# A change to a kernel

A Trainium2 kernel in Tile for eight cores. Each change is traced through the code before it is run; then its result is given, and at the end why.

## The inputs

From the reference program:

~~~python
D_MODEL = 2048
BATCH = 1
SEQ = 512
DEPTH = 1
EPS = 1e-6
D_MIX = 2 * D_MODEL
CONV_K = 4
CHUNK = 128
SSD_WIDTH = D_MIX // 2
SSD_HEAD_DIM = 64
SSD_HEADS = SSD_WIDTH // SSD_HEAD_DIM
SSD_GROUPS = 8
SSD_STATE = 128
SSD_XBC = SSD_WIDTH + 2 * SSD_GROUPS * SSD_STATE
LRU_WIDTH = D_MIX // 4
LRU_BLOCKS = 16
LRU_BLOCK = LRU_WIDTH // LRU_BLOCKS
LRU_C = 8.0
MLSTM_WIDTH = D_MIX // 4
MLSTM_HEADS = 4
MLSTM_HEAD_DIM = MLSTM_WIDTH // MLSTM_HEADS
MLSTM_QKV_BLOCK = 4
MLSTM_NBLK = MLSTM_WIDTH // MLSTM_QKV_BLOCK
MLSTM_KSCALE = MLSTM_HEAD_DIM ** -0.5
D_FF = ((8 * D_MODEL + 3 * 256 - 1) // (3 * 256)) * 256
IN_SIZES = (SSD_WIDTH, SSD_XBC, SSD_HEADS, LRU_WIDTH, LRU_WIDTH, MLSTM_WIDTH, MLSTM_WIDTH)
D_IN = sum(IN_SIZES)
IN_SPLITS = [sum(IN_SIZES[:i + 1]) for i in range(len(IN_SIZES) - 1)]
kernel_name = "hymba_ssd_rglru_mlstm_hybrid"
_first_inputs = setup_float32
_narrow_inputs = setup_float32
~~~

The reference program's inputs, by name, type and shape, before any split over the cores:

~~~text
x: bfloat16 [1, 512, 2048]
norm1_w: bfloat16 [1, 2048]
w_in: bfloat16 [1, 2048, 10272]
ssd_conv_w: bfloat16 [1, 4, 4096]
ssd_conv_b: bfloat16 [1, 4096]
ssd_dt_bias: bfloat16 [1, 32]
ssd_a_log: bfloat16 [1, 32]
ssd_d: bfloat16 [1, 32]
ssd_norm_w: bfloat16 [1, 2048]
lru_conv_w: bfloat16 [1, 4, 1024]
lru_conv_b: bfloat16 [1, 1024]
lru_w_a: bfloat16 [1, 16, 64, 64]
lru_b_a: bfloat16 [1, 1024]
lru_w_x: bfloat16 [1, 16, 64, 64]
lru_b_x: bfloat16 [1, 1024]
lru_lambda: bfloat16 [1, 1024]
ml_conv_w: bfloat16 [1, 4, 1024]
ml_conv_b: bfloat16 [1, 1024]
ml_w_q: bfloat16 [1, 256, 4, 4]
ml_w_k: bfloat16 [1, 256, 4, 4]
ml_w_v: bfloat16 [1, 256, 4, 4]
ml_w_if: bfloat16 [1, 3072, 8]
ml_b_if: bfloat16 [1, 8]
ml_norm_w: bfloat16 [1, 1024]
w_out: bfloat16 [1, 4096, 2048]
norm2_w: bfloat16 [1, 2048]
w_gate_up: bfloat16 [1, 2048, 11264]
w_down: bfloat16 [1, 5632, 2048]
norm_f_w: bfloat16 [2048]
~~~

## The kernel

This version passes the check below.

~~~python
import numpy as np
from concourse import mybir
import concourse.bass as bass
BF = mybir.dt.bfloat16
F32 = mybir.dt.float32
AF = mybir.ActivationFunctionType
ALU = mybir.AluOpType
AX = mybir.AxisListType
ALL = [list(range(8))]
C8 = ("core_a", "core_b", "hbm")
EPS = 1e-6
def input_shard_spec():
    return {
        "x": (None, C8, None),
        "w_out": (None, None, C8),
        "w_down": (None, None, C8),
        "lru_conv_w": (None, None, C8),
        "lru_conv_b": (None, C8),
        "lru_w_a": (None, C8, None, None),
        "lru_w_x": (None, C8, None, None),
        "lru_b_a": (None, C8),
        "lru_b_x": (None, C8),
        "lru_lambda": (None, C8),
        "norm2_w": (None, C8),
        "ssd_dt_bias": (None, C8),
        "ssd_a_log": (None, C8),
        "ssd_d": (None, C8),
        "ssd_norm_w": (None, C8),
        "norm_f_w": (C8,),
        "ml_norm_w": (None, C8),
    }
def kernel(tc, ins, outs):
    nc = tc.nc
    out = outs[0]
    V, S, G, T = nc.vector, nc.scalar, nc.gpsimd, nc.tensor
    I = {k: v for k, v in ins.items()}
    x = I["x"][0]
    w_in = I["w_in"][0].rearrange("(k p) n -> p k n", p=128)
    w_gu = I["w_gate_up"][0].rearrange("(k p) n -> p k n", p=128)
    from contextlib import ExitStack
    es = ExitStack()
    pool = es.enter_context(tc.tile_pool(name="main", bufs=1))
    pp = es.enter_context(tc.tile_pool(name="psum", bufs=8, space=bass.MemoryType.PSUM))
    mes = ExitStack()
    mix = mes.enter_context(tc.tile_pool(name="mix", bufs=1))
    def ps():
        return pp.tile([128, 512], F32, name="ps", tag="ps")
    def psb():
        return pp.tile([128, 1024], BF, name="psb", tag="ps")
    def new(shape, dt, name, tag=None):
        return pool.tile(shape, dt, name=name, tag=tag or name)
    def mnew(shape, dt, name, tag=None, bufs=None):
        return mix.tile(shape, dt, name=name, tag=tag or name, bufs=bufs)
    def t512(dt, name):
        return mix.tile([128, 512], F32, name=name, tag="f", bufs=8)
    def fslot(name):
        return mix.tile([128, 512], F32, name=name, tag="f", bufs=8)
    def bslot(name):
        return mix.tile([128, 512], BF, name=name, tag="b", bufs=6)
    def after(dma, ins):
        tc.add_manual_dep(dma.ins, ins.ins.name, mybir.DependencyInfo(mybir.DependencyClass.Sync, mybir.DependencyReason.DATA), reason="pace")
    ident = new([128, 128], BF, "ident")
    G.memset(ident[:], 1.0)
    G.affine_select(out=ident[:], in_=ident[:], pattern=[[1, 128]], compare_op=ALU.is_equal, fill=0.0, base=0, channel_multiplier=-1)
    onesb = new([128, 128], BF, "onesb")
    V.memset(onesb[:], 1.0)
    onesf = new([128, 128], F32, "onesf")
    V.memset(onesf[:], 1.0)
    mexp = new([128, 4], F32, "mexp")
    G.memset(mexp[:], -0.5)
    warm = new([128, 2], F32, "warm")
    V.memset(warm[:], 0.0)
    S.activation(warm[:, 1:2], warm[:, 0:1], AF.Exp)
    x64 = new([64, 2048], BF, "x64", tag="wil")
    xs64 = new([64, 2048], BF, "xs64", tag="BIG2")
    nc.sync.dma_start(out=x64[:], in_=x)
    pid = nc.sync.partition_id()
    wdtp = new([128, 16, 32], BF, "wdtp", tag="xoT")
    nstg = new([16, 128], BF, "nstg")
    S.dma_start(out=nstg[:], in_=I["norm1_w"][0].rearrange("(k p) -> k p", p=128))
    S.dma_start(out=wdtp[:], in_=w_in[:, :, 6144:6176])
    wi1 = new([128, 16, 704], BF, "wi1", tag="BIG1")
    xoA = new([64, 8, 256], BF, "xoA", tag="BIG3")
    def ldw(dst, src, mul, n, ks=slice(0, 16)):
        return nc.sync.dma_start(out=dst, in_=w_in[:, ks, bass.ds(pid * mul + src, n)])
    p1 = (pid // 2) * 2 + 1 - pid % 2
    mlc, ssc, mlb, ssb = I["ml_conv_w"][0], I["ssd_conv_w"][0], I["ml_conv_b"], I["ssd_conv_b"]
    D = nc.sync.dma_start
    stg0 = new([16, 128], BF, "stg0")
    ldw(wi1[:, :, 0:128], 8224, 128, 128)
    D(out=stg0[0:4, :], in_=mlc[:, bass.ds(pid * 128, 128)])
    nc.sync.dma_start(out=stg0[5:6, :], in_=I["lru_lambda"][:, :])
    D(out=stg0[4:5, :], in_=mlb[:, bass.ds(pid * 128, 128)])
    stg2 = new([16, 128], BF, "stg2")
    stg = new([64, 128], BF, "stg")
    V.memset(stg[:], 0.0)
    def lds(row, n, src):
        D(out=stg[row:row + n, :], in_=src)
    wq4 = mnew([128, 6, 4], BF, "wq4")
    wif = mnew([128, 3, 8], BF, "wif")
    hb = new([128, 16], BF, "hb")
    for n, nm in enumerate(["ml_w_q", "ml_w_k", "ml_w_v"]):
        D(out=wq4[:, n, :], in_=I[nm][0].rearrange("n c d -> (n c) d")[bass.ds(pid * 128, 128), :])
    D(out=wif[:], in_=I["ml_w_if"][0].rearrange("(n c) g -> c n g", n=3)[bass.ds(pid * 128, 128)])
    wgA = new([128, 8, 1408], BF, "wgA")
    wguv = I["w_gate_up"][0].rearrange("(r j p) n -> p j r n", j=2, p=128)
    def ldg(dst, j):
        ds_ = []
        for u in range(2):
            ds_.append(D(out=dst[:, :, 640 * u:640 * u + 640], in_=wguv[:, j, :, bass.ds(pid * 704 + 5632 * u, 640)]))
        for u in range(2):
            ds_.append(D(out=dst[:, :, 1280 + 64 * u:1344 + 64 * u], in_=wguv[:, j, :, bass.ds(pid * 704 + 5632 * u + 640, 64)]))
        return ds_
    cols = new([128, 64], F32, "cols")
    V.memset(cols[:, 16:64], 0.0)
    hcols = new([128, 64], F32, "hcols")
    identf = new([128, 128], F32, "identf")
    def rows3(src):
        hl = pool.tile([128, 64], F32, name="hl", tag="hl", bufs=1)
        hb_ = pool.tile([128, 40], BF, name="hib", tag="hib", bufs=1)
        G.memset(hl[:, 60:64], 0.0)
        V.tensor_copy(hb_[:, 0:20], src)
        V.tensor_copy(hl[:, 0:20], hb_[:, 0:20])
        V.tensor_tensor(hl[:, 40:60], src, hl[:, 0:20], ALU.subtract)
        V.tensor_copy(hb_[:, 20:40], hl[:, 40:60])
        V.tensor_copy(hl[:, 20:40], hb_[:, 20:40])
        V.tensor_tensor(hl[:, 40:60], hl[:, 40:60], hl[:, 20:40], ALU.subtract)
        p = ps()
        T.transpose(p[0:64, 0:128], hl[:], identf[:])
        r = pool.tile([64, 128], BF, name="rows", tag="rows", bufs=1)
        V.tensor_copy(r[:], p[0:64, 0:128])
        return r
    def rowbcb(src, dgt):
        for c in range(4):
            V.tensor_scalar(dgt[:, 128 * c:128 * c + 128], ident[:], src[:, c:c + 1], None, ALU.mult)
        p = ps()
        T.matmul(p[:], onesb[:], dgt[:], start=True, stop=True)
        return p
    xT = new([128, 4, 8, 256], BF, "xT", tag="XT")
    xq = new([128, 4, 256], BF, "xq", tag="hT")
    ssq = new([64, 2], F32, "ssq")
    def xk(k):
        return xT[:, k // 4, :, 64 * (k % 4):64 * (k % 4) + 64]
    PE, DV, AC = mybir.EngineType.PE, mybir.EngineType.DVE, mybir.EngineType.Activation
    rs = new([64, 1], F32, "rs")
    hbf = new([128, 16], F32, "hbf")
    aneg = new([128, 4], F32, "aneg")
    sp = new([128, 8], F32, "sp")
    cw = mnew([128, 16, 128], BF, "cw")
    cwi = {"mx": 0, "xs1": 0, "mxp": 4, "B": 8, "C": 12}
    cwc = {"mx": 60, "mxp": 22, "B": 34, "C": 38, "xs1": 30}
    wbd = mnew([128, 6, 128], BF, "wbd")
    wife = mnew([128, 3, 8, 2], BF, "wife")
    wbt = mnew([128, 6, 128], BF, "wbt")
    hq = mnew([128, 2, 128], BF, "hq")
    gw = mnew([128, 2, 16], BF, "gw")
    def mmk(acc, w, ks):
        for n in ks:
            T.matmul(acc[:].rearrange("p (r t) -> p r t", t=64), w[:, n, :], xk(n), start=(n == 0), stop=(n == 15))
    def diags(name, eng):
        for i in range(4):
            eng.tensor_scalar(cw[:, cwi[name] + i, :], ident[:], cols[:, cwc[name] + i:cwc[name] + i + 1], None, ALU.mult)
    def mkbd(n):
        V.tensor_tensor(wbd[:, n, :].rearrange("p (a b) -> p a b", b=4), bdm[:], wq4[:, n, :].unsqueeze(1).broadcast_to([128, 32, 4]), ALU.mult)
    POOL = mybir.EngineType.Pool
    es2 = ExitStack()
    es2.enter_context(tc.manual_schedule(engines={PE, DV, AC, POOL, mybir.EngineType.SP}))
    V.tensor_copy(identf[:], ident[:])
    def warmup(n):
        p = ps()
        for _ in range(n):
            T.matmul(p[:].rearrange("p (a b) -> p a b", a=4), onesb[:], onesb[:].unsqueeze(1).broadcast_to([128, 4, 128]), start=True, stop=True)
    warmup(7)
    pn1 = psb()
    T.transpose(pn1[:, 0:16], nstg[:], ident[0:16, 0:16])
    pmx = ps()
    mneg = new([128, 128], BF, "mneg")
    G.memset(mneg[:], 0.0)
    G.affine_select(out=mneg[:], in_=mneg[:], pattern=[[1, 128]], compare_op=ALU.is_ge, fill=-1e30, base=0, channel_multiplier=-1)
    bdm = mnew([128, 32, 4], BF, "bdm")
    G.memset(bdm[:], 1.0)
    G.affine_select(out=bdm[:], in_=bdm[:], pattern=[[-4, 32], [0, 4]], compare_op=ALU.is_ge, fill=0.0, base=0, channel_multiplier=1)
    G.affine_select(out=bdm[:], in_=bdm[:], pattern=[[4, 32], [0, 4]], compare_op=ALU.is_ge, fill=0.0, base=3, channel_multiplier=-1)
    upf = new([128, 128], F32, "upf")
    G.affine_select(out=upf[:], in_=onesf[:], pattern=[[1, 128]], compare_op=ALU.is_ge, fill=0.0, base=0, channel_multiplier=-1)
    sel = new([64, 20, 128], BF, "sel")
    sel0 = new([64, 20], BF, "sel0")
    evs = {}
    for nm in ("mx", "B", "C", "xs0", "lx"):
        evs[nm] = mnew([128, 516], BF, "ev" + nm)
        G.memset(evs[nm][:, 0:4], 0.0)
    evs["xs1"] = evs["B"]
    warmup(5)
    PAT = "R p f -> S p R f"
    with tc.collective(replica_groups=ALL, shared_outs=[xT[:]], sems=4) as cc:
        junk = [mnew([64, 1024], BF, "junk", tag="E", bufs=2) for _ in range(2)]
        S.activation(junk[0][:], x64[:, 0:1024], AF.Square, accum_out=ssq[:, 0:1])
        V.scalar_tensor_tensor(junk[1][:], x64[:, 1024:2048], 1.0, x64[:, 1024:2048], ALU.mult, ALU.mult, accum_out=ssq[:, 1:2])
        V.tensor_scalar(ssq[:, 1:2], ssq[:, 1:2], 1.0 / 2048, EPS, ALU.mult, ALU.add)
        S.activation(warm[:, 1:2], warm[:, 0:1], AF.Silu)
        V.scalar_tensor_tensor(rs[:], ssq[:, 0:1], 1.0 / 2048, ssq[:, 1:2], ALU.mult, ALU.add)
        G.tensor_tensor(rs[:], rs[:], mexp[0:64, 0:1], ALU.pow)
        V.tensor_copy(cols[:, 0:16], pn1[:, 0:16])
        def xscale(q):
            V.tensor_scalar(xs64[:, 512 * q:512 * q + 512], x64[:, 512 * q:512 * q + 512], rs[:], None, ALU.mult)
        xscale(0)
        for q in range(4):
            if q < 3:
                xscale(q + 1)
            p = psb()
            for i in range(4):
                T.transpose(p[:, 64 * i:64 * i + 64], xs64[:, 512 * q + 128 * i:512 * q + 128 * i + 128], ident[0:64, 0:64])
            xev = V.tensor_tensor(xq[:, q, :].rearrange("p (i t) -> p i t", i=4), p[:, 0:256].rearrange("p (i t) -> p i t", i=4),
                                  cols[:, 4 * q:4 * q + 4].unsqueeze(2).broadcast_to([128, 4, 64]), ALU.mult)
            n = cc.remote_dma_broadcast_einops(xT[:, q], xq[:, q, :], remote_sem=cc.sems[q], repeat=PAT)
            cc.wait_inc(cc.sems[q], n, acquire=[xT[:, q]])
    D(out=stg0[6:10, :], in_=ssc[:, bass.ds(pid * 128 + 2048, 128)])
    D(out=stg0[10:14, :], in_=ssc[:, bass.ds(pid * 128 + 3072, 128)])
    D(out=stg0[14:15, :], in_=ssb[:, bass.ds(pid * 128 + 2048, 128)])
    D(out=stg0[15:16, :], in_=ssb[:, bass.ds(pid * 128 + 3072, 128)])
    after(ldw(wi1[:, :, 128:256], 4096, 128, 128), xev)
    ldw(wi1[:, :, 256:384], 5120, 128, 128)
    ldw(wi1[:, :, 384:640], 2048, 256, 256)
    bif = I["ml_b_if"]
    ghead = pid // 2
    nc.sync.dma_start(out=hb[:, 0:4], in_=I["ssd_dt_bias"][0:1, :].broadcast_to([128, 4]))
    nc.sync.dma_start(out=hb[:, 4:8], in_=I["ssd_a_log"][0:1, :].broadcast_to([128, 4]))
    D(out=hb[:, 8:9], in_=bif[0:1, bass.ds(ghead, 1)].broadcast_to([128, 1]))
    D(out=hb[:, 9:10], in_=bif[0:1, bass.ds(ghead + 4, 1)].broadcast_to([128, 1]))
    for n, nm in enumerate(["ml_w_q", "ml_w_k", "ml_w_v"]):
        D(out=wq4[:, 3 + n, :], in_=I[nm][0].rearrange("n c d -> (n c) d")[bass.ds(p1 * 128, 128), :])
    lds(22, 4, mlc[:, bass.ds(p1 * 128, 128)])
    lds(47, 1, mlb[:, bass.ds(p1 * 128, 128)])
    lds(26, 4, ssc[:, bass.ds(pid * 256, 128)])
    lds(30, 4, ssc[:, bass.ds(pid * 256 + 128, 128)])
    lds(48, 2, ssb[:, bass.ds(pid * 256, 256)].rearrange("o (h c) -> (o h) c", h=2))
    lwa = mnew([128, 128], BF, "lwa")
    lwx = mnew([128, 128], BF, "lwx")
    G.memset(lwa[:], 0.0)
    G.memset(lwx[:], 0.0)
    warmup(6)
    p = psb()
    T.transpose(p[:, 0:6], stg0[0:6, :], ident[0:6, 0:6])
    V.tensor_copy(cols[:, 60:64], p[:, 0:4])
    V.tensor_copy(cols[:, 59:60], p[:, 4:5])
    V.tensor_copy(cols[:, 55:56], p[:, 5:6])
    diags("mx", V)
    mmk(pmx, wi1[:, :, 0:128], range(0, 4))
    for n in range(3):
        mkbd(n)
    for g in range(2):
        V.tensor_copy(wife[:, :, :, g].rearrange("p n (h r) -> p n h r", r=2),
                      wif[:, :, 4 * g:4 * g + 4].unsqueeze(3).broadcast_to([128, 3, 4, 2]))
    p = psb()
    for n in range(3):
        T.transpose(p[:, 128 * n:128 * n + 128], wbd[:, n, :], ident[:])
    V.tensor_copy(wbt[:, 0:3, :].rearrange("p a b -> p (a b)"), p[:, 0:384])
    mmk(pmx, wi1[:, :, 0:128], range(4, 8))
    p = ps()
    for n in range(2):
        T.matmul(p[:, 0:16], wbt[:, n, :], wife[:, n].rearrange("p a b -> p (a b)"), start=(n == 0), stop=(n == 1))
    T.matmul(p[:, 16:32], wbt[:, 2, :], wife[:, 2].rearrange("p a b -> p (a b)"), start=True, stop=True)
    V.tensor_copy(gw[:].rearrange("p a b -> p (a b)"), p[:, 0:32])
    mmk(pmx, wi1[:, :, 0:128], range(8, 12))
    mmk(pmx, wi1[:, :, 0:128], range(12, 16))
    ptp = psb()
    T.transpose(ptp[:, 0:16], stg0[:], ident[0:16, 0:16])
    mx = evs["mx"]
    V.tensor_copy(mx[:, 4:260], pmx[:, 0:256])
    S.activation(mx[:, 260:516], pmx[:, 256:512], AF.Copy)
    V.tensor_copy(cols[:, 34:42], ptp[:, 6:14])
    V.tensor_copy(cols[:, 50:52], ptp[:, 14:16])
    yall = new([128, 4, 8, 512], BF, "yall", tag="R32")
    mxall = new([128, 8, 516], BF, "mxall", tag="MX")
    gall = new([128, 8, 12], F32, "gall")
    gmine = mnew([128, 8, 12], F32, "gmine")
    G.memset(gmine[:], 0.0)
    def evict(p, nm):
        t = evs[nm]
        if nm in ("B", "C"):
            S.activation(t[:, 4:516], p[:], AF.Copy)
        else:
            V.tensor_copy(t[:, 4:516], p[:])
        return t
    def proj(w):
        p = ps()
        mmk(p, w, range(16))
        return p
    def vconv(src, wc, bc, hw):
        acc = fslot("cacc")
        V.tensor_scalar(acc[:], src[:, 4:516], hw[:, wc + 3:wc + 4], hw[:, bc:bc + 1], ALU.mult, ALU.add)
        for kk in range(3):
            V.scalar_tensor_tensor(acc[:], src[:, 1 + kk:513 + kk], hw[:, wc + kk:wc + kk + 1], acc[:], ALU.mult, ALU.add)
        return acc
    def conv(src, name):
        p = ps()
        for kk in range(4):
            T.matmul(p[:], cw[:, cwi[name] + kk, :], src[:, 1 + kk:513 + kk], start=(kk == 0), stop=(kk == 3))
        return p
    def cumsum(src, n, name):
        pre = new([128, 4 * n], F32, name + "p")
        V.memset(pre[:, 0:n], 0.0)
        V.tensor_copy(pre[:, n:2 * n], src[:, 0:n])
        for c in (2, 3):
            V.tensor_tensor(pre[:, n * c:n * c + n], pre[:, n * c - n:n * c], src[:, n * c - n:n * c], ALU.add)
        p = ps()
        T.matmul(p[:, 0:4 * n], upf[:], src, start=True, stop=False)
        T.matmul(p[:, 0:4 * n], onesf[:], pre[:], start=False, stop=True)
        t = new([128, 4 * n], F32, name)
        V.tensor_copy(t[:], p[:, 0:4 * n])
        return t
    bank = {0: (0, 0), 1: (1, 0), 3: (1, 384), 2: (2, 0)}
    off = {0: 0, 1: 512, 3: 896, 2: 1024}
    spans = [(0, 0, 512), (1, 512, 512), (2, 1024, 256)]
    def scores(lhs, rhs, nk):
        banks = [ps(), ps(), ps()]
        for j in range(4):
            b, o = bank[j]
            w = 512 - 128 * j
            for n in range(nk):
                T.matmul(banks[b][:, o:o + w], lhs(n)[:, 128 * j:128 * j + 128], rhs(n)[:, 128 * j:512], start=(n == 0), stop=(n == nk - 1))
        return banks
    def colsum(dst, src, last):
        for c in range(4):
            T.matmul(dst[:, c:c + 1], src[:, 128 * c:128 * c + 128], onesb[:, 0:1], start=True, stop=True)
    def rpow(src):
        G.tensor_tensor(src, src, mexp[:], ALU.pow)
    with tc.collective(replica_groups=ALL, shared_outs=[mxall[:], gall[:], yall[:], xoA[:]], sems=7) as cc:
        sems = cc.sems
        def ag(dst, src, sem):
            n = cc.remote_dma_broadcast_einops(dst, src, remote_sem=sem, repeat=PAT)
            cc.wait_inc(sem, n, acquire=[dst])
        mc = mnew([128, 2, 512], BF, "mc")
        ag(mxall[:], mx[:], sems[0])
        pcv = conv(mx, "mx")
        S.activation(mc[:, 0, :], pcv[:], AF.Silu, bias=cols[:, 59:60])
        accB = ps()
        diags("B", V)
        diags("C", V)
        mmk(accB, wi1[:, :, 128:256], range(0, 16))
        eB = evict(accB, "B")
        pg = ps()
        for c in range(4):
            T.matmul(pg[:, 16 * c:16 * c + 16], mc[:, 0, 128 * c:128 * c + 128], gw[:, 0, :], start=True, stop=False)
            T.matmul(pg[:, 16 * c:16 * c + 16], mx[:, 4 + 128 * c:132 + 128 * c], gw[:, 1, :], start=False, stop=True)
        pdt = ps()
        for n in range(16):
            T.matmul(pdt[0:64, 0:32], xq[:, n // 4, 64 * (n % 4):64 * (n % 4) + 64], wdtp[:, n, :], start=(n == 0), stop=(n == 15))
        V.tensor_copy(gmine[0:64, :, 8:12], pdt[0:64, 0:32].rearrange("p (s h) -> p s h", s=8))
        gev = V.tensor_copy(gmine[:, :, 0:8].rearrange("p s (c g) -> p c s g", g=2), pg[:, 0:64].rearrange("p (c s g) -> p c s g", c=4, g=2))
        n = cc.remote_dma_broadcast_einops(gall[:], gmine[:], remote_sem=sems[1], rearrange="R p S f -> S p R f")
        cc.wait_inc(sems[1], n, acquire=[gall[:]])
        n = cc.remote_dma_broadcast_einops(xoA[:], x64[:].rearrange("p (s f) -> p s f", s=8), remote_sem=sems[6], rearrange="R p S f -> S p R f")
        cc.wait_inc(sems[6], n, acquire=[xoA[:]])
        V.tensor_tensor(sel0[:], ident[0:64, 0:20], ident[0:64, 20:40], ALU.add)
        V.tensor_tensor(sel0[:], sel0[:], ident[0:64, 40:60], ALU.add)
        G.tensor_copy(sel[:], sel0[:].unsqueeze(2).broadcast_to([64, 20, 128]))
        def ldg_(row, n, src):
            G.dma_start(out=stg2[row:row + n, :], in_=src)
        ldg_(0, 2, I["norm2_w"][0].rearrange("(k p) -> k p", p=128))
        ldg_(2, 4, I["lru_conv_w"][0])
        ldg_(6, 1, I["lru_conv_b"][:, :])
        ldg_(7, 1, I["lru_b_a"][:, :])
        ldg_(8, 1, I["lru_b_x"][:, :])
        ldg_(9, 2, I["ssd_norm_w"][0].rearrange("(k p) -> k p", p=128))
        ldg_(11, 1, I["ml_norm_w"][:, :])
        dtt = new([128, 4, 4], F32, "dtt")
        V.tensor_copy(hbf[:, 0:8], hb[:, 0:8])
        for i in range(2):
            V.tensor_tensor(dtt[64 * i:64 * i + 64], gall[0:64, i::2, 8:12], hbf[0:64, 0:4].unsqueeze(1).broadcast_to([64, 4, 4]), ALU.add)
        accC = ps()
        mmk(accC, wi1[:, :, 256:384], range(0, 4))
        bT = mnew([128, 512], BF, "bT")
        cT = mnew([128, 512], BF, "cT")
        xsT = mnew([128, 2, 512], BF, "xsT")
        S.activation(bT[:], conv(eB, "B")[:], AF.Silu, bias=cols[:, 50:51])
        for n in range(3, 6):
            mkbd(n)
        dts = new([128, 4, 4], F32, "dts")
        S.activation(aneg[:], hb[:, 4:8], AF.Exp)
        S.activation(dts[:], dtt[:], AF.Softplus)
        S.activation(sp[:, 0:1], cols[:, 55:56], AF.Softplus, scale=-1.0)
        V.tensor_copy(hbf[:, 8:10], hb[:, 8:10])
        mxp = mnew([128, 516], BF, "mxp")
        nc.sync.dma_start(out=mxp[:], in_=mxall[:, bass.ds(p1, 1), :].rearrange("p a f -> p (a f)"))
        gs = new([128, 4, 2], F32, "gs")
        gred = V.tensor_reduce(gs[:].rearrange("p c g -> p (c g)"), gall[:, :, 0:8].rearrange("p r f -> p f r"), AX.X, ALU.add)
        wil = new([128, 16, 128], BF, "wil")
        wiz = new([128, 16, 256], BF, "wiz", tag="BIG2")
        wig = new([128, 16, 256], BF, "wig", tag="BIG3")
        after(ldw(wil[:], 7200, 128, 128), gred)
        after(ldw(wiz[:], 0, 256, 256), gred)
        after(ldw(wig[:, :, 0:128], 6176, 128, 128), gred)
        after(ldw(wig[:, :, 128:256], 9248, 128, 128), gred)
        dcolb = new([128, 2], BF, "dcolb")
        for j in range(2):
            for hh in range(2):
                D(out=dcolb[64 * hh:64 * hh + 64, j:j + 1],
                            in_=I["ssd_d"][0:1, 2 * j + hh:2 * j + hh + 1].broadcast_to([64, 1]))
        for b in range(2):
            D(out=lwa[64 * b:64 * b + 64, 64 * b:64 * b + 64], in_=I["lru_w_a"][0, b])
            D(out=lwx[64 * b:64 * b + 64, 64 * b:64 * b + 64], in_=I["lru_w_x"][0, b])
        wfb = new([128, 256], BF, "wfb")
        D(out=wfb[:], in_=I["norm_f_w"].rearrange("(o n) -> o n", o=1).broadcast_to([128, 256]))
        for d in ldg(wgA, 0):
            after(d, gred)
        V.tensor_tensor(gs[:], gs[:], hbf[:, 8:10].unsqueeze(1).broadcast_to([128, 4, 2]), ALU.add)
        dal = new([128, 4, 5], F32, "dal")
        S.activation(dal[:, :, 4:5], gs[:, :, 1:2], AF.Softplus, scale=-1.0)
        mmk(accC, wi1[:, :, 256:384], range(4, 10))
        V.scalar_tensor_tensor(dal[:, :, 0:4], dts[:], -1.0, aneg[:].unsqueeze(1).broadcast_to([128, 4, 4]), ALU.mult, ALU.mult)
        V.tensor_scalar(sp[:, 2:3], sp[:, 0:1], -4.0, None, ALU.mult)
        V.tensor_scalar(sp[:, 3:4], sp[:, 0:1], 4.0, None, ALU.mult)
        mmk(accC, wi1[:, :, 256:384], range(10, 16))
        eC = evict(accC, "C")
        accX = ps()
        mmk(accX, wi1[:, :, 384:512], range(0, 4))
        xoT = new([128, 2, 512], BF, "xoT")
        p = psb()
        for j in range(2):
            for r in range(8):
                T.transpose(p[:, 512 * j + 64 * r:512 * j + 64 * r + 64], xoA[:, r, 128 * j:128 * j + 128], ident[0:64, 0:64])
        S.activation(xoT[:].rearrange("p j t -> p (j t)"), p[:], AF.Copy)
        csl = cumsum(dal[:].rearrange("p c n -> p (c n)"), 5, "cs")[:].rearrange("p (c n) -> p c n", n=5)
        S.activation(cT[:], conv(eC, "C")[:], AF.Silu, bias=cols[:, 51:52])
        cs, nb = csl[:, :, 0:4], csl[:, :, 4]
        ncs = new([128, 16], F32, "ncs")
        mmk(accX, wi1[:, :, 384:512], range(4, 8))
        csam = new([128, 4, 5], F32, "csam")
        V.tensor_copy(csam[:, :, 0:4], cs)
        V.tensor_tensor(csam[:, :, 4], gs[:, :, 0], nb, ALU.add)
        csrows = rows3(csam[:].rearrange("p c n -> p (c n)"))
        V.tensor_scalar(ncs[:].rearrange("p (c h) -> p c h", c=4), cs, -1.0, None, ALU.mult)
        pst_ = psb()
        T.transpose(pst_[:, 0:50], stg[0:50, :], ident[0:50, 0:50])
        V.tensor_copy(cols[:, 22:34], pst_[:, 22:34])
        V.tensor_copy(cols[:, 47:50], pst_[:, 47:50])
        V.tensor_scalar(hcols[:, 26:50], cols[:, 26:50], 0.5, None, ALU.mult)
        diags("mxp", V)
        mmk(accX, wi1[:, :, 384:512], range(8, 10))
        abk = new([128, 4], F32, "abk")
        V.tensor_scalar(abk[:], csam[:, :, 4], float(-np.log(16.0)), None, ALU.add)
        S.activation(mc[:, 1, :], conv(mxp, "mxp")[:], AF.Silu, bias=cols[:, 47:48])
        p = psb()
        for n in range(2):
            T.transpose(p[:, 128 * n:128 * n + 128], wbd[:, 3 + n, :], ident[:])
        V.tensor_copy(wbt[:, 3:5, :].rearrange("p a b -> p (a b)"), p[:, 0:256])
        p = ps()
        for n in range(2):
            T.matmul(p[:, 128 * n:128 * n + 128], wbt[:, 3 * n, :], wbt[:, 3 * n + 1, :], start=True, stop=True)
        V.tensor_copy(hq[:].rearrange("p a b -> p (a b)"), p[:, 0:256])
        mmk(accX, wi1[:, :, 384:512], range(10, 12))
        pa = ps()
        for c in range(4):
            T.matmul(pa[:, 128 * c:128 * c + 128], sel[:, 5 * c + 4, :], csrows[:], start=True, stop=True)
        mxm = mnew([128, 512], F32, "mxm")
        V.tensor_tensor_scan(mxm[:], pa[:], onesb[:, 0:1].broadcast_to([128, 512]), 0.0, ALU.max, ALU.bypass)
        wvc = mnew([128, 2, 256], BF, "wvc")
        vs = mnew([128, 2], F32, "vs")
        for n in range(2):
            V.tensor_reduce(vs[:, n:n + 1], wq4[:, 3 * n + 2, :], AX.X, ALU.add)
            V.tensor_scalar(vs[:, n:n + 1], vs[:, n:n + 1], -1.0 / 256, None, ALU.mult)
            V.tensor_scalar(wvc[:, n, 128 * n:128 * n + 128], wbd[:, 3 * n + 2, :], vs[:, n:n + 1], None, ALU.add)
            V.tensor_scalar(wvc[:, n, 128 - 128 * n:256 - 128 * n], onesb[:], vs[:, n:n + 1], None, ALU.mult)
        mmk(accX, wi1[:, :, 384:512], range(12, 16))
        ex0 = evict(accX, "xs0")
        diags("xs1", V)
        sc = mnew([128, 1280], BF, "sc")
        bk = scores(lambda n: bT, lambda n: cT, 1)
        for b, o, w in spans:
            S.activation(sc[:, o:o + w], bk[b][:, 0:w], AF.Copy)
        py = [None, None]
        prs = [None] * 4
        es_ = [None] * 4
        def headA(h):
            pc = ps()
            for c in range(4):
                T.matmul(pc[:, 128 * c:128 * c + 128], sel[:, 5 * c + h, :], csrows[:], start=True, stop=True)
            cd = fslot("cdh")
            V.tensor_tensor(cd[:].rearrange("p (c t) -> p c t", c=4), pc[:].rearrange("p (c t) -> p c t", c=4),
                            mneg[:].unsqueeze(1).broadcast_to([128, 4, 128]), ALU.add)
            e = es_[h] = mnew([128, 1280], BF, "E", bufs=2)
            for j in range(4):
                b = ncs[:, 4 * j + h:4 * j + h + 1]
                if j < 3:
                    S.activation(e[:, off[j] + 128:off[j] + 512 - 128 * j], pc[:, 128 * j + 128:512], AF.Exp, bias=b)
            for j in range(4):
                b = ncs[:, 4 * j + h:4 * j + h + 1]
                S.activation(e[:, off[j]:off[j] + 128], cd[:, 128 * j:128 * j + 128], AF.Exp, bias=b)
        def headP(h):
            prs[h] = mnew([128, 1280], BF, "P", bufs=4)
            V.tensor_tensor(prs[h][:], es_[h][:], sc[:], ALU.mult)
        def headB(h):
            jt, hh = h // 2, h % 2
            if hh == 0:
                py[jt] = ps()
            y = py[jt][64 * hh:64 * hh + 64]
            for j in range(4):
                T.matmul(y[:, 128 * j:512], xd[:, 4 * j + h, :], prs[h][:, off[j]:off[j] + 512 - 128 * j], start=(j == 0), stop=False)
            T.matmul(y[:, :], dd[:, jt, 64 * hh:64 * hh + 64], xsT[:, jt, :], start=False, stop=True)
        accX = ps()
        mmk(accX, wi1[:, :, 512:640], range(0, 6))
        headA(0)
        vc0 = vconv(ex0, 26, 48, hcols)
        th0 = fslot("th")
        S.activation(th0[:], vc0[:], AF.Tanh)
        mmk(accX, wi1[:, :, 512:640], range(6, 16))
        ex1 = evict(accX, "xs1")
        headA(1)
        headP(0)
        V.scalar_tensor_tensor(xsT[:, 0, :], th0[:], 1.0, vc0[:], ALU.add, ALU.mult)
        wgB = new([128, 8, 1408], BF, "wgB", tag="BIG1")
        ldg(wgB, 1)
        pst2 = psb()
        T.transpose(pst2[:, 0:12], stg2[0:12, :], ident[0:12, 0:12])
        for lo, hi, a in ((16, 18, 0), (42, 46, 2), (52, 55, 6), (56, 59, 9)):
            V.tensor_copy(cols[:, lo:hi], pst2[:, a:a + hi - lo])
        V.tensor_scalar(hcols[:, 52:59], cols[:, 52:59], 0.5, None, ALU.mult)
        plx = ps()
        mmk(plx, wil, range(0, 8))
        uT = mnew([128, 2, 512], BF, "uT")
        for n in range(2):
            p = ps()
            T.matmul(p[:], hq[:, n, :], mc[:, n, :], start=True, stop=True)
            S.activation(uT[:, n, :], p[:], AF.Copy)
        pc1 = conv(ex1, "xs1")
        vc1, th1 = fslot("vc1"), fslot("th")
        S.activation(vc1[:], pc1[:], AF.Identity, scale=0.5, bias=hcols[:, 49:50])
        S.activation(th1[:], vc1[:], AF.Tanh)
        pmt = ps()
        for c in range(4):
            T.matmul(pmt[:, c:c + 1], mxm[0:1, 128 * c:128 * c + 128], onesf[0:1, 0:1], start=True, stop=True)
        headP(1)
        headA(2)
        mmk(plx, wil, range(8, 10))
        V.scalar_tensor_tensor(xsT[:, 1, :], th1[:], 1.0, vc1[:], ALU.add, ALU.mult)
        en = new([128, 4], F32, "en")
        V.tensor_tensor(en[:], nb, pmt[:, 0:4], ALU.subtract)
        V.tensor_scalar(en[:], en[:], 41.0, None, ALU.min)
        cd = fslot("cd")
        V.tensor_tensor(cd[:].rearrange("p (c t) -> p c t", c=4), mxm[:].rearrange("p (c t) -> p c t", c=4),
                        mneg[:].unsqueeze(1).broadcast_to([128, 4, 128]), ALU.subtract)
        mmk(plx, wil, range(10, 16))
        lx = evict(plx, "lx")
        headP(2)
        vv = mnew([128, 4, 256], BF, "vv")
        for half in range(2):
            p = ps()
            for i in range(2):
                c = 2 * half + i
                T.matmul(p[:, 256 * i:256 * i + 256], mx[:, 4 + 128 * c:132 + 128 * c], wvc[:, 0, :], start=True, stop=False)
                T.matmul(p[:, 256 * i:256 * i + 256], mxp[:, 4 + 128 * c:132 + 128 * c], wvc[:, 1, :], start=False, stop=True)
            V.tensor_copy(vv[:, 2 * half:2 * half + 2, :].rearrange("p c e -> p (c e)"), p[:])
        em = mnew([128, 1280], BF, "E", bufs=2)
        for j in range(4):
            S.activation(em[:, off[j]:off[j] + 128], cd[:, 128 * j:128 * j + 128], AF.Exp, scale=-1.0, bias=abk[:, j:j + 1])
            if j < 3:
                S.activation(em[:, off[j] + 128:off[j] + 512 - 128 * j], mxm[:, 128 * j + 128:512], AF.Exp, scale=-1.0, bias=abk[:, j:j + 1])
        S.activation(en[:], en[:], AF.Exp)
        ptx = psb()
        for c in range(4):
            for j in range(2):
                T.transpose(ptx[:, 256 * c + 128 * j:256 * c + 128 * j + 128], xsT[:, j, 128 * c:128 * c + 128], ident[:])
        pz0 = ps()
        mmk(pz0, wiz[:, :, 0:128], range(0, 8))
        headA(3)
        xd = mnew([128, 16, 64], BF, "xd2")
        V.tensor_tensor(xd[:], ptx[:].rearrange("p (g e) -> p g e", e=64),
                        dts[:].rearrange("p c h -> p (c h)").unsqueeze(2).broadcast_to([128, 16, 64]), ALU.mult)
        dcol = new([128, 2], F32, "dcol")
        V.tensor_copy(dcol[:], dcolb[:])
        dd = mnew([128, 2, 128], BF, "dd")
        for j in range(2):
            V.tensor_scalar(dd[:, j, :], ident[:], dcol[:, j:j + 1], None, ALU.mult)
        lc = vconv(lx, 42, 52, cols)
        lxb = bslot("lxb")
        V.tensor_copy(lxb[:], lc[:])
        prm = new([128, 1280], BF, "prm", tag="wil")
        bk = scores(lambda n: mc[:, n, :], lambda n: uT[:, n, :], 2)
        for b, o, w in spans:
            V.tensor_tensor(prm[:, o:o + w], bk[b][:, 0:w], em[:, o:o + w], ALU.mult)
        headP(3)
        mmk(pz0, wiz[:, :, 0:128], range(8, 16))
        sz = mnew([128, 2, 512], BF, "sz")
        def gate(j, pz):
            th = fslot("th")
            S.activation(th[:], pz[:], AF.Tanh, scale=0.5)
            V.scalar_tensor_tensor(sz[:, j, :], th[:], 1.0, pz[:], ALU.add, ALU.mult)
        gate(0, pz0)
        headB(0)
        headB(1)
        pz1 = ps()
        mmk(pz1, wiz[:, :, 128:256], range(0, 8))
        lt = []
        for (w, b) in ((lwa, 53), (lwx, 54)):
            p = ps()
            T.matmul(p[:], w[:], lxb[:], start=True, stop=True)
            t = fslot("lt%d" % b)
            S.activation(t[:], p[:], AF.Tanh, scale=0.5, bias=hcols[:, b:b + 1])
            lt.append(t)
        la = fslot("la")
        S.activation(la[:], lt[0][:], AF.Exp, scale=sp[:, 2:3], bias=sp[:, 2:3])
        lth = fslot("lth")
        S.activation(lth[:], lt[0][:], AF.Tanh, scale=sp[:, 3:4], bias=sp[:, 3:4])
        la2 = lt[0]
        S.activation(la2[:], la[:], AF.Square)
        mmk(pz1, wiz[:, :, 128:256], range(8, 16))
        yg = [fslot("yg0"), fslot("yg1")]
        sqs = [bslot("sqs"), bslot("sqs")]
        mst = new([128, 4, 4], F32, "mst")
        def ssd_out(j):
            V.scalar_tensor_tensor(yg[j][:], py[j][:], 0.5, sz[:, j, :], ALU.mult, ALU.mult)
            S.activation(sqs[j][:], yg[j][:], AF.Square)
        ssd_out(0)
        V.scalar_tensor_tensor(lt[1][:], lt[1][:], 1.0, lxb[:], ALU.add, ALU.mult)
        headB(2)
        headB(3)
        gate(1, pz1)
        ssd_out(1)
        V.scalar_tensor_tensor(la2[:], la2[:], 1.0, lth[:], ALU.add, ALU.mult)
        V.tensor_scalar(la2[:], la2[:], 1e-18, None, ALU.max)
        S.activation(la2[:], la2[:], AF.Ln)
        woS = new([128, 16, 256], BF, "woS", tag="BIG2")
        wov = I["w_out"][0]
        wos = wov[0:2048, :].rearrange("(r j p) n -> p j r n", j=2, p=128)
        woL = new([128, 16, 256], BF, "woL", tag="MX")
        nc.sync.dma_start(out=woL[:], in_=wov[2048:4096, :].rearrange("(k p) n -> p k n", p=128))
        for j in range(2):
            nc.sync.dma_start(out=woS[:, 8 * j:8 * j + 8, :], in_=wos[:, j])
        pn = [ps(), ps()]
        for m in range(2):
            for j in range(4):
                T.matmul(pn[m][:, 128 * j:512], vv[:, j, 128 * m:128 * m + 128], prm[:, off[j]:off[j] + 512 - 128 * j], start=(j == 0), stop=(j == 3))
        pd = ps()
        for c in range(4):
            for j in range(c + 1):
                T.matmul(pd[:, c:c + 1], prm[:, off[j] + 128 * (c - j):off[j] + 128 * (c - j) + 128], onesb[:, 0:1], start=(j == 0), stop=(j == c))
        pga = ps()
        mmk(pga, wig[:, :, 0:128], range(0, 5))
        pv = ps()
        for j in range(2):
            for c in range(4):
                T.matmul(pv[:, 4 * j + c:4 * j + c + 1], sqs[j][:, 128 * c:128 * c + 128], onesb[:, 0:1], start=True, stop=True)
        V.tensor_scalar(mst[:, 3, :], pv[:, 0:4], 1.0 / 256, EPS, ALU.mult, ALU.add)
        V.scalar_tensor_tensor(mst[:, 3, :], pv[:, 4:8], 1.0 / 256, mst[:, 3, :], ALU.mult, ALU.add)
        rpow(mst[:, 3, :])
        V.scalar_tensor_tensor(mst[:, 0, :], pd[:, 0:4], -1.0, en[:], ALU.mult, ALU.max)
        V.tensor_tensor(mst[:, 0, :], pd[:, 0:4], mst[:, 0, :], ALU.max)
        V.scalar_tensor_tensor(mst[:, 1, :], mst[:, 0, :], EPS, mst[:, 0, :], ALU.mult, ALU.mult)
        mmk(pga, wig[:, :, 0:128], range(5, 14))
        pyr = rowbcb(mst[:, 3, :], bslot("dgb"))
        for j in range(2):
            yssd = bslot("yssd")
            V.scalar_tensor_tensor(yssd[:], yg[j][:], cols[:, 56 + j:57 + j], pyr[:], ALU.mult, ALU.mult)
            ag(yall[:, 2 + j], yssd[:], sems[4 + j])
        sqm = [bslot("sqm"), bslot("sqm")]
        for m in range(2):
            S.activation(sqm[m][:], pn[m][:], AF.Square)
        nsb = mnew([128, 512], F32, "nsb", tag="mxm")
        S.activation(nsb[:], pn[0][:], AF.Copy, scale=hcols[:, 58:59])
        mmk(pga, wig[:, :, 0:128], range(14, 16))
        pvv = ps()
        for m in range(2):
            for c in range(4):
                T.matmul(pvv[:, 4 * m + c:4 * m + c + 1], sqm[m][:, 128 * c:128 * c + 128], onesb[:, 0:1], start=True, stop=True)
        V.scalar_tensor_tensor(mst[:, 2, :], pvv[:, 0:4], 1.0 / 256, mst[:, 1, :], ALU.mult, ALU.add)
        V.scalar_tensor_tensor(mst[:, 2, :], pvv[:, 4:8], 1.0 / 256, mst[:, 2, :], ALU.mult, ALU.add)
        rpow(mst[:, 2, :])
        po = ps()
        mmk(po, wig[:, :, 128:256], range(0, 12))
        lg = pga
        lg2 = fslot("lg2")
        S.activation(lg2[:], lg[:], AF.Square)
        S.activation(la2[:], la2[:], AF.Exp, scale=0.5)
        V.tensor_scalar(lg2[:], lg2[:], 0.044715, 1.0, ALU.mult, ALU.add)
        V.tensor_tensor(lg2[:], lg2[:], lg[:], ALU.mult)
        pmr = rowbcb(mst[:, 2, :], bslot("dgb"))
        S.activation(lg2[:], lg2[:], AF.Tanh, scale=0.7978845608028654)
        V.scalar_tensor_tensor(la2[:], la2[:], 0.5, lt[1][:], ALU.mult, ALU.mult)
        lh = lth
        V.tensor_tensor_scan(lh[:], la[:], la2[:], 0.0, ALU.mult, ALU.add)
        V.scalar_tensor_tensor(lg2[:], lg2[:], 1.0, lg[:], ALU.add, ALU.mult)
        ylru = bslot("ylru")
        V.scalar_tensor_tensor(ylru[:], lh[:], 0.5, lg2[:], ALU.mult, ALU.mult)
        ag(yall[:, 0], ylru[:], sems[2])
        mmk(po, wig[:, :, 128:256], range(12, 16))
        ot = fslot("zt")
        S.activation(ot[:], po[:], AF.Tanh, scale=0.5)
        V.scalar_tensor_tensor(ot[:], ot[:], 1.0, pmr[:], ALU.add, ALU.mult)
        yml = bslot("yml")
        V.tensor_tensor(yml[:], nsb[:], ot[:], ALU.mult)
        ag(yall[:, 1], yml[:], sems[3])
        xow = new([128, 2, 512], BF, "xow", tag="wil")
        for j in range(2):
            V.tensor_scalar(xow[:, j, :], xoT[:, j, :], cols[:, 16 + j:17 + j], None, ALU.mult)
        ph = [ps(), ps()]
        def oproj(j, kind, first=False, last=False, rs_=range(8)):
            for r in rs_:
                w = (woL if kind < 2 else woS)[:, 8 * (kind % 2) + r, 128 * j:128 * j + 128]
                T.matmul(ph[j][:], w, yall[:, kind, r, :], start=(first and r == 0), stop=(last and r == 7))
        oproj(0, 2, first=True)
        oproj(1, 2, first=True)
        oproj(0, 3)
        oproj(0, 0)
        oproj(1, 3, rs_=range(0, 4))
        oproj(0, 1, last=True)
        oproj(1, 3, rs_=range(4, 8))
        oproj(1, 0)
        oproj(1, 1, last=True)
    es2.close()
    mes.close()
    ffn = es.enter_context(tc.tile_pool(name="ffn", bufs=1, reuse_waits="tile"))
    def fnew(shape, dt, name, bufs=1):
        return ffn.tile(shape, dt, name=name, tag=name, bufs=bufs)
    hwA = new([128, 8, 512], BF, "hwA", tag="XT")
    hwB = new([128, 8, 520], BF, "hwB", tag="BIG3")
    hT = new([128, 2, 512], BF, "hT")
    wg = [wgA, wgB]
    hx = [hwA, hwB]
    es3 = ExitStack()
    es3.enter_context(tc.manual_schedule(engines={PE, DV, AC, POOL}))
    with tc.collective(replica_groups=ALL, shared_outs=[hwA[:], hwB[:]], sems=2) as cc:
        sems = cc.sems
        def ag(dst, src, sem):
            n = cc.remote_dma_broadcast_einops(dst, src, remote_sem=sem, repeat="R p f -> S p R f")
            cc.wait_inc(sem, n, acquire=[dst])
        hw = [fnew([128, 512], BF, "hw0"), fnew([128, 520], BF, "hw1")]
        sqh = fnew([128, 2, 512], BF, "sqh")
        for j in range(2):
            V.scalar_tensor_tensor(hw[j][:, 0:512], ph[j][:], cols[:, 16 + j:17 + j], xow[:, j, :], ALU.mult, ALU.add)
            if j == 0:
                ag(hwA[:], hw[0][:], sems[0])
            V.tensor_tensor(hT[:, j, :], ph[j][:], xoT[:, j, :], ALU.add)
            S.activation(sqh[:, j, :], hT[:, j, :], AF.Square)
        first = [(ps(), ps()) for _ in range(2)]
        def ff(acc, f, u, j):
            for r in range(8):
                T.matmul(acc[:], wg[j][:, r, 640 * u + 128 * f:640 * u + 128 * f + 128], hx[j][:, r, 0:512],
                         start=(j == 0 and r == 0), stop=(j == 1 and r == 7))
        ff(first[0][0], 0, 0, 0)
        pst = ps()
        for c in range(4):
            for j in range(2):
                T.matmul(pst[:, c:c + 1], sqh[:, j, 128 * c:128 * c + 128], onesb[:, 0:1], start=(j == 0), stop=(j == 1))
        V.tensor_copy(hw[1][:, 512:516], pst[:, 0:4])
        V.tensor_tensor(hw[1][:, 516:520], pst[:, 0:4], hw[1][:, 512:516], ALU.subtract)
        ag(hwB[:], hw[1][:], sems[1])
        ff(first[0][1], 0, 1, 0)
        first.append((ps(), ps()))
        for f in range(1, 3):
            for u in range(2):
                ff(first[f][u], f, u, 0)
    r32 = new([128, 64, 256], BF, "r32", tag="R32")
    wd, wdt, actt = r32[:, 0:40, :], r32[:, 40:44, :], r32[:, 48:64, :].rearrange("p (r a) n -> p r (a n)", a=2)
    st = new([128, 4], F32, "st")
    stred = V.tensor_reduce(st[:], hwB[:, :, 512:520].rearrange("p r (t c) -> p c r t", t=2), AX.XY, ALU.add)
    wdv = I["w_down"][0].rearrange("(r f) n -> r f n", r=8)
    for r in range(8):
        after(nc.sync.dma_start(out=wd[:, 5 * r:5 * r + 5, :], in_=wdv[r, 0:640, :].rearrange("(j p) n -> p j n", p=128)), stred)
    for i in range(2):
        after(nc.sync.dma_start(out=wdt[64 * i:64 * i + 64], in_=wdv[i::2, 640:704, :].rearrange("r p n -> p r n")), stred)
    V.tensor_scalar(st[:], st[:], 1.0 / 2048, EPS, ALU.mult, ALU.add)
    G.tensor_tensor(st[:], st[:], mexp[:], ALU.pow)
    r2 = fnew([128, 512], F32, "r2")
    dg2 = fnew([128, 512], BF, "dg2")
    def ag(cc, dst, src, sem):
        n = cc.remote_dma_broadcast_einops(dst, src, remote_sem=sem, repeat="R p f -> S p R f")
        cc.wait_inc(sem, n, acquire=[dst])
    acts = [fnew([128, 8, 512], BF, "act%d" % f) for f in range(3)]
    acts += [new([128, 8, 512], BF, "act3", tag="BIG2"), new([128, 8, 512], BF, "act4", tag="MX")]
    with tc.collective(replica_groups=ALL, shared_outs=[a[:] for a in acts] + [actt[0:64]], sems=6) as cc:
        def finish_ff(f, pgt, pup):
            n = 128 if f < 5 else 64
            g = fnew([128, 512], F32, "fg", bufs=2)
            s = fnew([128, 512], BF, "fs", bufs=2)
            u = fnew([128, 512], BF, "fu", bufs=2)
            a = fnew([128, 512], BF, "fa", bufs=2)
            V.tensor_tensor(g[0:n], pgt, r2[0:n], ALU.mult)
            S.activation(s[0:n], g[0:n], AF.Silu)
            V.tensor_tensor(u[0:n], pup, r2[128 - n:128], ALU.mult)
            V.tensor_tensor(a[0:n], s[0:n], u[0:n], ALU.mult)
            ag(cc, acts[f][:] if f < 5 else actt[0:64], a[0:n], cc.sems[f])
        for f in range(3):
            for u in range(2):
                ff(first[f][u], f, u, 1)
        V.tensor_copy(r2[:], rowbcb(st[:], dg2)[:])
        for f in range(3):
            finish_ff(f, first[f][0][:], first[f][1][:])
        for f in range(3, 5):
            pgu = (ps(), ps())
            for u in range(2):
                for j in range(2):
                    ff(pgu[u], f, u, j)
            finish_ff(f, pgu[0][:], pgu[1][:])
        pgu = ps()
        for j in range(2):
            for r in range(8):
                T.matmul(pgu[:], wg[j][:, r, 1280:1408], hx[j][:, r, 0:512],
                         start=(j == 0 and r == 0), stop=(j == 1 and r == 7))
        finish_ff(5, pgu[0:64, :], pgu[64:128, :])
    V.tensor_copy(actt[64:128, 0::2, :], actt[0:64, 1::2, :])
    fin_ = new([128, 4, 8, 256], BF, "fin", tag="XT")
    fin, finl = fin_[:, 0:3], fin_[:, 3].rearrange("p r n -> p (r n)").rearrange("p (s r n) -> p s r n", s=2, r=8)
    fsa = new([128, 4, 8, 1], F32, "fsa")
    pf = [ps() for _ in range(4)]
    pf3 = [pf[3], ps()]
    def down(c, fs_, lo=0, hi=256, acc=None):
        acc = acc or pf[c]
        for f in fs_:
            for r in range(8 if f < 5 else 4):
                if f < 5:
                    T.matmul(acc[:, lo:hi], acts[f][:, r, 128 * c:128 * c + 128], wd[:, 5 * r + f, lo:hi], start=False, stop=False)
                else:
                    T.matmul(acc[:, lo:hi], actt[:, 2 * r, 128 * c:128 * c + 128], wdt[:, r, lo:hi], start=False, stop=(r == 3))
    for c in range(3):
        for j in range(2):
            T.matmul(pf[c][:, 128 * j:128 * j + 128], hT[:, j, 128 * c:128 * c + 128], ident[:], start=(j == 0), stop=False)
    down(0, range(4))
    down(1, range(4))
    with tc.collective(replica_groups=ALL, shared_outs=[fin_[:], fsa[:]], sems=5) as cc:
        def bc(dst, src, sem):
            return cc.remote_dma_broadcast_einops(dst, src, remote_sem=sem, repeat="R p f -> S p R f")
        def send(c):
            fo = fnew([128, 256], BF, "fo", bufs=2)
            fst = fnew([128, 1], F32, "fst", bufs=2)
            fj = fnew([128, 256], BF, "fj", bufs=2)
            if c < 3:
                down(c, range(4 if c < 2 else 0, 6))
                V.tensor_tensor(fo[:], pf[c][:, 0:256], wfb[:], ALU.mult)
                n = bc(fin[:, c], fo[:], cc.sems[c])
                S.activation(fj[:], pf[c][:, 0:256], AF.Square, accum_out=fst[:])
                n += bc(fsa[:, c], fst[:], cc.sems[c])
                cc.wait_inc(cc.sems[c], n, acquire=[fin[:, c], fsa[:, c]])
                return
            fst2 = fnew([128, 1], F32, "fst2")
            for h in range(2):
                T.matmul(pf3[h][:, 128 * h:128 * h + 128], hT[:, h, 128 * c:128 * c + 128], ident[:], start=True, stop=False)
                down(c, range(6), 128 * h, 128 * h + 128, pf3[h])
                foh = V.tensor_tensor(fo[:, 128 * h:128 * h + 128], pf3[h][:, 128 * h:128 * h + 128], wfb[:, 128 * h:128 * h + 128], ALU.mult)
                n = bc(finl[:, h], fo[:, 128 * h:128 * h + 128], cc.sems[3 + h])
                S.activation(fj[:, 128 * h:128 * h + 128], pf3[h][:, 128 * h:128 * h + 128], AF.Square, accum_out=(fst2 if h == 0 else fst)[:])
                if h == 0:
                    cc.wait_inc(cc.sems[3], n, acquire=[finl[:, 0]])
                    store(2)
            V.tensor_tensor(fst[:], fst[:], fst2[:], ALU.add)
            flush(foh)
            n += bc(fsa[:, c], fst[:], cc.sems[4])
            cc.wait_inc(cc.sems[4], n, acquire=[finl[:, 1], fsa[:, c]])
        def store(c):
            fs = fnew([128, 1], F32, "fsum", bufs=2)
            V.tensor_reduce(fs[:], fsa[:, c].rearrange("p r o -> p (r o)"), AX.X, ALU.add)
            V.tensor_scalar(fs[:], fs[:], 1.0 / 2048, EPS, ALU.mult, ALU.add)
            G.tensor_tensor(fs[:], fs[:], mexp[:, 0:1], ALU.pow)
            ob = fnew([128, 8, 256], BF, "ob", bufs=4)
            for h in range(2):
                if c < 3:
                    V.tensor_scalar(ob[:, 4 * h:4 * h + 4], fin[:, c, 4 * h:4 * h + 4, :], fs[:], None, ALU.mult)
                else:
                    V.tensor_scalar(ob[:, 4 * h:4 * h + 4].rearrange("p r (s n) -> p s r n", s=2), finl[:, :, 4 * h:4 * h + 4, :], fs[:], None, ALU.mult)
                pending.append(((S if h else nc.sync), c, h, ob))
        pending = []
        def flush(dep=None):
            for eng, c, h, ob in pending:
                d = eng.dma_start(out=out[0, 128 * c:128 * c + 128, 1024 * h:1024 * h + 1024],
                                  in_=ob[:, 4 * h:4 * h + 4].rearrange("p r n -> p (r n)"))
                if dep is not None:
                    after(d, dep)
            pending.clear()
        send(0)
        send(1)
        store(0)
        flush()
        send(2)
        store(1)
        flush()
        send(3)
        store(3)
        flush()
    es3.close()
    es.close()
~~~

## The check

Each version is built for the chip and then run in the instruction-level simulator with its race detector on. The run must end, and the outputs must be finite and agree with the reference within bounds. A version can fail by a data race, a semaphore race, a deadlock, NaN or inf, wrong values, a read of memory that it has not written, or a refusal by the build. The simulator fills memory that was never written with NaN and refuses most reads of bytes that still belong to an earlier tile. Tile gives a tile its slot at its first write; tiles of one tag take their slots in the order in which the code first writes them, while other ready work may be reordered; a deadlock over slots is found when the kernel is built.

## Change 1, to the kernel above

~~~diff
--- before.py
+++ after.py
@@ -196,10 +196,9 @@
         junk = [mnew([64, 1024], BF, "junk", tag="E", bufs=2) for _ in range(2)]
         S.activation(junk[0][:], x64[:, 0:1024], AF.Square, accum_out=ssq[:, 0:1])
         V.scalar_tensor_tensor(junk[1][:], x64[:, 1024:2048], 1.0, x64[:, 1024:2048], ALU.mult, ALU.mult, accum_out=ssq[:, 1:2])
-        V.tensor_scalar(ssq[:, 1:2], ssq[:, 1:2], 1.0 / 2048, EPS, ALU.mult, ALU.add)
         S.activation(warm[:, 1:2], warm[:, 0:1], AF.Silu)
-        V.scalar_tensor_tensor(rs[:], ssq[:, 0:1], 1.0 / 2048, ssq[:, 1:2], ALU.mult, ALU.add)
-        G.tensor_tensor(rs[:], rs[:], mexp[0:64, 0:1], ALU.pow)
+        V.tensor_scalar(rs[:], ssq[:, 0:1], ssq[:, 1:2], 1.0 / 2048, ALU.add, ALU.mult)
+        G.tensor_scalar(rs[:], rs[:], EPS, -0.5, ALU.add, ALU.pow)
         V.tensor_copy(cols[:, 0:16], pn1[:, 0:16])
         def xscale(q):
             V.tensor_scalar(xs64[:, 512 * q:512 * q + 512], x64[:, 512 * q:512 * q + 512], rs[:], None, ALU.mult)
@@ -849,20 +848,22 @@
         def store(c):
             fs = fnew([128, 1], F32, "fsum", bufs=2)
             V.tensor_reduce(fs[:], fsa[:, c].rearrange("p r o -> p (r o)"), AX.X, ALU.add)
-            V.tensor_scalar(fs[:], fs[:], 1.0 / 2048, EPS, ALU.mult, ALU.add)
-            G.tensor_tensor(fs[:], fs[:], mexp[:, 0:1], ALU.pow)
+            G.tensor_scalar(fs[:], fs[:], 2048 * EPS, -0.5, ALU.add, ALU.pow)
             ob = fnew([128, 8, 256], BF, "ob", bufs=4)
-            for h in range(2):
-                if c < 3:
-                    V.tensor_scalar(ob[:, 4 * h:4 * h + 4], fin[:, c, 4 * h:4 * h + 4, :], fs[:], None, ALU.mult)
-                else:
-                    V.tensor_scalar(ob[:, 4 * h:4 * h + 4].rearrange("p r (s n) -> p s r n", s=2), finl[:, :, 4 * h:4 * h + 4, :], fs[:], None, ALU.mult)
-                pending.append(((S if h else nc.sync), c, h, ob))
+            if c < 3:
+                for h in range(2):
+                    V.tensor_scalar(ob[:, 4 * h:4 * h + 4], fin[:, c, 4 * h:4 * h + 4, :], fs[:], SQ, ALU.mult, ALU.mult)
+                    pending.append(((S if h else nc.sync), c, 4 * h, 4, ob))
+                return
+            for h in range(4):
+                V.tensor_scalar(ob[:, 2 * h:2 * h + 2].rearrange("p r (s n) -> p s r n", s=2), finl[:, :, 2 * h:2 * h + 2, :], fs[:], SQ, ALU.mult, ALU.mult)
+                pending.append(((S if h % 2 else nc.sync), c, 2 * h, 2, ob))
+        SQ = 2048.0 ** 0.5
         pending = []
         def flush(dep=None):
-            for eng, c, h, ob in pending:
-                d = eng.dma_start(out=out[0, 128 * c:128 * c + 128, 1024 * h:1024 * h + 1024],
-                                  in_=ob[:, 4 * h:4 * h + 4].rearrange("p r n -> p (r n)"))
+            for eng, c, r, n, ob in pending:
+                d = eng.dma_start(out=out[0, 128 * c:128 * c + 128, 256 * r:256 * (r + n)],
+                                  in_=ob[:, r:r + n].rearrange("p r n -> p (r n)"))
                 if dep is not None:
                     after(d, dep)
             pending.clear()
~~~

### Trace

1. The hunks, in order.
 - Hunk 1a: removes the in-place `V.tensor_scalar(ssq[:, 1:2], ...)` and the `V.scalar_tensor_tensor(rs[:], ...)`. One `V.tensor_scalar(rs[:], ssq[:, 0:1], ssq[:, 1:2], 1.0 / 2048, ALU.add, ALU.mult)` replaces them. Buffers: `ssq` [64, 2] F32 and `rs` [64, 1] F32.
 - Hunk 1b: the `G.tensor_tensor` pow with `mexp` becomes `G.tensor_scalar(rs[:], rs[:], EPS, -0.5, ALU.add, ALU.pow)`.
 - Hunk 2a: in `store`, the V scaling of `fs` goes, and G adds `2048 * EPS` and raises to -0.5.
 - Hunk 2b: the `ob` products gain a second scalar `SQ`. For `c == 3` there are four products of two rank blocks each instead of two products of four.
 - Hunk 2c: `SQ` is a new name. `pending` holds five fields, and `flush` indexes by `r` and `n`.
 - No semaphore, PSUM bank, tile or pool tag is added.

2. Arithmetic of hunk 1. Let a and b be the two half sums of squares. Before: `ssq[:, 1:2]` = b/2048 + EPS, then `rs` = a/2048 + that, then the power -0.5. After: op0 adds the pointer scalar, giving a + b. Op1 multiplies by 1/2048, giving the mean. G adds 1e-6 and raises to -0.5. The result is (mean + EPS)^-0.5 both ways. Is the base ever zero or negative? The sums are of squares and EPS is positive, so the power is finite.

3. Who writes `ssq` before the new read? Column 0 comes from `S.activation(junk[0][:], ..., accum_out=ssq[:, 0:1])`. Column 1 comes from `V.scalar_tensor_tensor(junk[1][:], ..., accum_out=ssq[:, 1:2])`. Both lines stand before the new instruction and cover all 64 partitions, so no unwritten byte is read. Nothing else reads `ssq` later, so the lost in-place update strands no reader.

4. Could the pointer scalar be stale? The writer of `ssq[:, 1:2]` is now the V instruction directly in front. The Trainium skill's VectorE page warns that the drain does not make a same-engine read-after-write safe, a [P, 1] statistic used as the next scalar operand being its example. The removed instruction had the same neighbour, but read the column as a stream. What closes it is that the framework records each access of a tile, a scalar operand's included, and generates the waits. The printed `V.tensor_scalar(vs[:, n:n + 1], ...)` followed by `V.tensor_scalar(wvc[...], ..., vs[:, n:n + 1], ...)` shows that form, a V-written scalar read by the next V instruction. Column 0 crosses from ACT to DVE and takes an ordinary semaphore wait. ACT's following Silu touches only `warm`, so nothing there depends on V's new instruction and no cycle arises.

5. Operand legality of hunk 1. One pointer scalar plus one immediate: the VectorE page gives an immediate as fp32 whatever the other scalar's dtype, and `ssq` is F32. Input and pointer start at partition 0, so no quadrant clash exists. For G, `rs` lies in SBUF, both scalars are immediates, and pow is an operation that G executes already in `rpow`. Is the two-immediate form with pow refused on G? No printed line or rule refuses it; the Trainium skill does not list the ALU operations per engine. A small doubt stays.

6. Order on G. The instruction keeps its place between the memsets and later G work. Its input comes from V and its output feeds V's `xscale(0)`. In V's program order the writer of `rs` precedes the `cols` copy and `xscale(0)`, so the V-G-V chain runs forward only.

7. Arithmetic of `store`. `fs` is the sum q over eight ranks. Before: (q/2048 + EPS)^-0.5. After: G gives (q + 2048·EPS)^-0.5 = (2048·(q/2048 + EPS))^-0.5, which is the old value divided by sqrt(2048). The product then multiplies by `fs` and by `SQ` = 2048^0.5, about 45.25, and the factor cancels. 2048·EPS is 0.002048, the correct scaled epsilon. The intermediate inside the instruction is fp32, so bf16 rounding happens once at `ob`.

8. Is `SQ` bound when used? `SQ = 2048.0 ** 0.5` is executed after `def store` and before `send(0)`. The first `store` call is `store(0)` after `send(1)`, and `store(2)` inside `send(3)` is later still. The closure finds it. `pending` is likewise bound before any call.

9. The `c < 3` path by hand. h=0: writes `ob[:, 0:4]`, appends (sync, c, 0, 4, ob); `flush` writes columns 256·0 to 256·4, 0:1024. h=1: `ob[:, 4:8]`, appends (S, c, 4, 4, ob), columns 1024:2048. These equal the old ranges. `return` then keeps the second loop from running.

10. The `c == 3` path. `finl` is [128, 2, 8, 128]. For h=0 the source `finl[:, :, 0:2, :]` is [128, 2, 2, 128]. The output `ob[:, 0:2]` viewed as "p s r n" is [128, 2, 2, 128], matching. For h=1 blocks 2:4, for h=3 blocks 6:8. DMAs cover 0:512, 512:1024, 1024:1536, 1536:2048, each reading `ob[:, r:r + 2]` as 512 contiguous elements. All 2048 columns are written once, with no overlap. Patterns have a partition dim and three free dims, the same rank as the old ones. Partition steps stay in dim 0.

11. Waits and slots. For c=3, the `fin` data is acquired by `cc.wait_inc(cc.sems[3], ...)` for `finl[:, 0]` and `cc.wait_inc(cc.sems[4], ...)` for `finl[:, 1]` and `fsa[:, c]`, both issued before `store(3)`. `ob` has `bufs=4` and four `store` calls, so no slot is reused. `fsum` has two slots; the third use waits on the first's products, which depend on no later store. Does `flush(foh)` still unpack correctly? At that point `pending` holds only store(2)'s two tuples of five, matching `for eng, c, r, n, ob`, and `after(d, dep)` refers to a product already issued.

12. Do two DMAs per queue in the last flush conflict? They read separate quarters of `ob` and write separate columns, each behind its own product. Completion order between them is irrelevant.

13. Weighing. The arithmetic cancels, every shape matches, all reads have writers. The riskiest new access is the scalar read of `ssq[:, 1:2]` directly behind its accumulator write, closed by tracked dependencies on the tile. The remaining doubt is acceptance of the G pow form with immediates. The forecast is that the version should run clean.

Verdict before the run: it passes the check (chance of passing: 91 in 100).

### Result

The version was refused by the build.

~~~text
AssertionError: tensor_scalar on nc.gpsimd: op0=add and op1=pow must each be one of bypass, add, subtract, mult, max, min, is_equal, is_gt, is_ge, is_le, is_lt, the Pool engine's TENSOR_SCALAR op set (neuron-cc: NCC_IXCG966 "Instruction engine check failed (Pool)"; a bit-vector op pair is a Vector-engine-only form there, NCC_IBIR766). not_equal and the bit-vector ops run on nc.vector.tensor_scalar; divide, pow, mod and abs_max on neither engine's tensor_scalar
~~~

## Trying a fix

The message refuses `tensor_scalar` on `nc.gpsimd` because its two operations, `add` and `pow`, must each be in the Pool set; `add` is in it, `pow` is not. The first such line is `G.tensor_scalar(rs[:], rs[:], EPS, -0.5, ALU.add, ALU.pow)`, set by hunk 1b; `store` repeats the slip with `2048 * EPS`. Step 5 left this form as a small doubt, reasoning from `rpow`, but `rpow` uses `G.tensor_tensor`, whose pow the passing kernel builds. The same message excludes pow from `tensor_scalar` on Vector too. A repair can supply the epsilon and then the power through `G.tensor_tensor` with `mexp`, as the passing kernel does. Adding the epsilon on G, in an instruction of its own, keeps the Vector instructions removed, as the change intended; putting it back on V would undo that.

~~~diff
--- before.py
+++ after.py
@@ -199,5 +199,6 @@
         S.activation(warm[:, 1:2], warm[:, 0:1], AF.Silu)
         V.tensor_scalar(rs[:], ssq[:, 0:1], ssq[:, 1:2], 1.0 / 2048, ALU.add, ALU.mult)
-        G.tensor_scalar(rs[:], rs[:], EPS, -0.5, ALU.add, ALU.pow)
+        G.tensor_scalar(rs[:], rs[:], EPS, None, ALU.add)
+        G.tensor_tensor(rs[:], rs[:], mexp[0:64, 0:1], ALU.pow)
         V.tensor_copy(cols[:, 0:16], pn1[:, 0:16])
         def xscale(q):
@@ -849,5 +850,6 @@
             fs = fnew([128, 1], F32, "fsum", bufs=2)
             V.tensor_reduce(fs[:], fsa[:, c].rearrange("p r o -> p (r o)"), AX.X, ALU.add)
-            G.tensor_scalar(fs[:], fs[:], 2048 * EPS, -0.5, ALU.add, ALU.pow)
+            G.tensor_scalar(fs[:], fs[:], 2048 * EPS, None, ALU.add)
+            G.tensor_tensor(fs[:], fs[:], mexp[:, 0:1], ALU.pow)
             ob = fnew([128, 8, 256], BF, "ob", bufs=4)
             if c < 3:
~~~

Both pow steps return to the form of the passing kernel, and the remaining Pool `tensor_scalar` has only `add`, which the message admits. `mexp` holds -0.5 in every column, so the values are those of the change. New is a Pool write read by the next Pool instruction on the same partitions, a tracked dependency. The build stopped early, so the four-part store of c = 3 has not been checked; its shapes and column ranges agree on paper. Chance of passing: 89 in 100.

The patched version passed the check.

The run confirms that both sites build with the power in `G.tensor_tensor`, and that the four-part store passes; no chip ran it. The patch cures the fault and gives up only the add and power in one Pool instruction. "putting it back on V would undo that" is false for `rs`: V's existing `tensor_scalar` could add `2048 * EPS` instead of scaling, with `2048.0 ** 0.5` as second scalar in `xscale`.

## Why change 1 failed

The deciding rule comes from the message: an operation is legal per instruction form, and the power belongs to no `tensor_scalar`, on Pool or on Vector. Shapes, memory and values play no part. Before the change these lines were protected because they raised to the power with `G.tensor_tensor(..., ALU.pow)`, the exponent read from the tile `mexp`, after V had added the epsilon.

On a chip. The build refuses this version, so no program exists and nothing reaches a chip.

The trace in hindsight. Step 5 met the faulty line and passed it: "pow is an operation that G executes already in `rpow`". Legality was carried from one instruction to another on the strength of the shared op name, and the question was then left as "A small doubt stays."

The printed code gave a warning. Every power in the passing kernel is a `tensor_tensor` against `mexp`, a tile filled with -0.5 only for that use, and no `G.tensor_scalar` appears in it; `diags` is always called with `V`. The added form was thus without precedent.

The second site went unchecked: step 7 proved the arithmetic of the `store` line but never asked whether Pool accepts it. Step 13 named the `ssq` scalar read as the riskiest access, though the doubt of step 5 was the real one. The patched version keeps that read and passes, and the counts in steps 9 to 11 hold.

To carry over. When a change merges an add and a power into one Pool `tensor_scalar`, check both ops against that instruction's own op set; a `pow` that the engine accepts in `tensor_tensor` does not make it legal there.
